# A change to a kernel

A Trainium2 kernel in raw Bass. Each change is traced through the code before it is run; then its result is given, and at the end why.

## The inputs

From the reference program:

~~~python
D_MODEL = 1024
BATCH = 1
SEQ = 256
DEPTH = 2
NSA_HEADS = 8
NSA_HEAD_DIM = 64
NSA_KV_HEADS = 2
NSA_GROUP = NSA_HEADS // NSA_KV_HEADS
NSA_WIDTH = NSA_HEADS * NSA_HEAD_DIM
KV_WIDTH = NSA_KV_HEADS * NSA_HEAD_DIM
CMP_LEN = 32
CMP_STRIDE = 16
CMP_HIDDEN = 256
SLC_LEN = 64
SLC_TOPN = 16
WINDOW = 512
Q_BLOCK = 128
RET_HEADS = 4
RET_HEAD_DIM = 128
RET_WIDTH = RET_HEADS * RET_HEAD_DIM
RET_CHUNK = 128
MEM_LEN = 256
MEM_HEADS = 4
MEM_HEAD_DIM = D_MODEL // MEM_HEADS
D_FF = 2816
EPS = 1e-6
NEG = -1e30
IN_SIZES = (NSA_WIDTH,
            KV_WIDTH, KV_WIDTH,
            KV_WIDTH, KV_WIDTH,
            KV_WIDTH, KV_WIDTH,
            NSA_HEADS * 3,
            RET_WIDTH, RET_WIDTH, RET_WIDTH, RET_WIDTH)
IN_WIDTH = sum(IN_SIZES)
IN_OFFSETS = tuple(int(o) for o in np.cumsum(IN_SIZES)[:-1])
CHUNK = 64
POOL_WIDTH = D_MODEL // 2
POOL_WINDOWS = (2, 4, 8, 16)
N_POOL_GROUPS = len(POOL_WINDOWS)
POOL_GROUP = POOL_WIDTH // N_POOL_GROUPS
HEAD_DIM = 64
def setup_inputs(seed=0):
    out = dict(first_inputs(seed))
    for name, value in second_inputs(seed + 1).items():
        if name != "x":
            out[name + "_2"] = value
    return out
def setup_inputs(seed=0):
    import zlib
    import numpy as np
    out = dict(_drawn_inputs(seed))
    spreads = {}
    factors = {'ffn1_post_g': 2.892,
     'ret_gn_g': 3.911,
     'xa_pre_g': 2.73,
     'ffn2_pre_g': 3.61,
     'ffn2_post_g': 4.885,
     'g_pre_mix_2': 3.092,
     'pool_scale_2': 5.69,
     'g_post_mix_2': 4.824,
     'g_pre_ffn_2': 4.545,
     'g_post_ffn_2': 5.03}
    for name, (base, spread) in spreads.items():
        noise = np.random.default_rng([zlib.crc32(name.encode()), seed]).standard_normal(out[name].shape)
        drawn = base * np.exp(spread * noise) if base else spread * noise
        out[name] = __import__('jax').numpy.asarray(drawn.astype(out[name].dtype))
    for name, factor in factors.items():
        out[name] = (out[name] * factor).astype(out[name].dtype)
    return out
~~~

## The kernel

This version passes the check below. Parts that the changes do not touch are left out, as marked.

~~~python
from contextlib import ExitStack
import numpy as np
import concourse.bass as bass
from concourse import mybir
F32 = mybir.dt.float32
F32R = mybir.dt.float32r
I32 = mybir.dt.int32
ALU = mybir.AluOpType
ACT = mybir.ActivationFunctionType
AX = mybir.AxisListType
T = 256
DM = 1024
# ... lines 13 to 24 left out
NSPLIT = 3
AHEAD = 2
NG = 2
NREG = 13312
# ... lines 29 to 34 stand in the diff
        self.n, self.value, self.counted = 0, {}, False
# ... lines 36 to 42 left out
    def at(self, *name):
        return self.sem, self.value[name] if self.counted else self.step
    def last(self):
# ... lines 46 to 49 left out
    def wait_ge(self, sem, value):
        if self.met.get(sem.name, 0) < value:
            self.met[sem.name] = value
            self.e.wait_ge(sem, value)
# ... lines 54 to 59 left out
def constants():
# ... lines 61 to 67 left out
    end = start + 31
# ... lines 69 to 108 left out
def weight_items(A):
# ... lines 110 to 113 left out
    for s, (kind, l, f) in enumerate(STAGES):
# ... lines 115 to 152 left out
        elif kind == "sparse":
            wi = A["w_in_2"][l, :, :]
            for k0, k1 in ((0, 3), (3, 6), (6, 8)):
                item(s, "index", rows(wi, k0, k1, 2048, 2632), k1 - k0, 584)
# ... lines 157 to 163 stand in the diff
            for j in range(18):
                if j < 16:
                    item(s, "ff1", rows(f1, 0, 8, 256 * j, 256 * j + 256), 8, 256)
                if j >= 2:
                    item(s, "ff2", rows(f2, 2 * j - 4, 2 * j - 2, 0, 1024), 2, 1024)
    return out
def gain_rows(A):
    out = []
    for s, (kind, l, f) in enumerate(STAGES):
# ... lines 173 to 177 left out
        name = {"ffn": f + "_pre_g", "hybrid": "mix_pre_g", "memory": "xa_pre_g", "sparse": "g_pre_mix_2",
                "relu": "g_pre_ffn_2"}[kind]
# ... lines 180 to 182 left out
            out.append(((s, "ret"), [(0, A["ret_gn_g"][l, :]), (512, A["nsa_out_g"][l, :])]))
# ... lines 184 to 189 stand in the diff
    for i, ((s, tag, c), src, k, n) in enumerate(items):
        if tag == "q_r" and not own:
            own, outs = True, 0
# ... lines 193 to 199 stand in the diff
    return place, before
def build(nc, A, out):
    ctx = ExitStack()
    with ctx:
# ... lines 204 to 207 left out
        RAW = sb("raw", NRAW * 2048)
# ... lines 209 to 221 left out
        R = sb("region", NREG)
# ... lines 223 to 226 left out
        PS = ctx.enter_context(nc.psum_tensor("ps", [128, 8, 512], F32))
# ... lines 228 to 255 left out
        R2 = {"ffn": R2F, "relu": R2F, "hybrid": R2H, "memory": R2M}
# ... lines 257 to 284 left out
        HN = R[:, 3072:4096].rearrange("p (m n) -> p m n", m=2)
        UP, UPB = PS[:, 0:2, 0:256], PS[:, 0:2, 256:512]
        GATE, GATEB = PS[:, 2:4, 0:256], PS[:, 2:4, 256:512]
# ... lines 288 to 294 stand in the diff
        kvT = R[:, 1024:2048]
# ... lines 296 to 337 left out
        U = R[:, 4352:5376]
# ... lines 339 to 347 left out
        sPT = [R[:, 5376:6400], R[:, 2048:3072]]
# ... lines 349 to 356 stand in the diff
        items = weight_items(A)
        number = {x[0]: i for i, x in enumerate(items)}
        place, before = home_of(items)
        homes = [(WHI[:, i * 2048:(i + 1) * 2048], WLO[:, i * 2048:(i + 1) * 2048]) for i in range(NSPLIT)]
# ... lines 361 to 383 left out
        def kind_of(s):
            return STAGES[s][0]
        FIRST = {"ffn": (("gate", 0), ("up", 0)), "relu": (("ff1", 0), ("ff1", 1)), "hybrid": (("v_r", 0), ("v_r", 1)),
                 "memory": (("wq", 0), ("wq", 1)), "sparse": (("index", 0), ("index", 1), ("index", 2))}
        BY_K = {"ffn": False, "relu": False, "hybrid": True, "memory": False, "sparse": True}
        def first_items(s):
            return [number[s, tag, c] for tag, c in FIRST[kind_of(s)]]
        def sync(e):
            q = Queue(e)
            def load(i):
                (s, tag, c), src, k, n = items[i]
                dst = raw_of(i).rearrange("p (k n) -> p k n", k=k)
                if i >= NRAW:
                    q.wait_ge(*dve.at("lo", i - NRAW))
                if tag != "q_n":
                    e.dma_start(dst, src).then_inc(*raw_in[i % NRAW].did(("raw", i)))
                    return
                for f in range(2):
                    for a in range(2):
                        c0 = 256 * a + 128 * c + 64 * f
                        o = dst[:, :, f * 128 + a * 64:f * 128 + a * 64 + 64]
                        e.dma_start(o, rows(src, 0, 8, c0, c0 + 64)).then_inc(*raw_in[i % NRAW].did(("raw", i)))
# ... lines 406 to 420 left out
        def gpsimd(e):
            q = Queue(e)
            def tt(o, a, b, op, *names):
                q.wait_ge(*pool.last())
                e.tensor_tensor(o, a, b, op).then_inc(*pool.did(*names))
# ... lines 426 to 460 left out
            def small_loads():
# ... lines 462 to 468 left out
                q.wait_ge(*pool.last())
                e.memset(SC[:, :], 0.0).then_inc(*pool.did(("sc",)))
                q.wait_ge(*pool.last())
                e.memset(PC[:, :], 0.0).then_inc(*pool.did(("pc",)))
            def ffn(s):
                relu = kind_of(s) == "relu"
                for j in range(2 if relu else 1, 15 if relu else 10):
                    if s == 0 and j == 1:
                        small_loads()
                    if s in (0, 4) and j == 5:
                        q.wait_ge(*dve.at("hidden", s, 0))
# ... lines 480 to 483 left out
                    q.wait_ge(*act.at("hidden_hi", s, j))
                    tt(HL[j % 2], H[:, j % 2, :], HH[j % 2].bitcast(F32), ALU.subtract, ("hidden", s, j))
            def hybrid(s):
                l = STAGES[s][1]
                q.wait_ge(*dve.at("hidden", s - 1, 10))
# ... lines 489 to 491 left out
                q.wait_ge(*pool.last())
# ... lines 493 to 522 left out
            def sparse(s):
                l = STAGES[s][1]
                q.wait_ge(*dve.at("hidden", s - 1, 15 if l else 10))
# ... lines 526 to 543 left out
                q.wait_ge(*pool.last())
# ... lines 545 to 549 left out
            q.wait_ge(*pool.last())
            e.memset(MHALF, -0.5).then_inc(*pool.did(("mhalf",)))
            q.wait_ge(*pool.last())
# ... lines 553 to 560 left out
        def scalar(e):
            q = Queue(e)
            at = {"split": 0}
            def put(o, i, f, *names, **kw):
                q.wait_ge(*act.last())
                e.activation(o, i, f, **kw).then_inc(*act.did(*names))
            def split_to(i):
                while at["split"] <= min(i, len(items) - 1):
                    n = at["split"]
                    at["split"] += 1
                    k, w = items[n][2:4]
                    raw, hi = raw_of(n), homes[place[n]][0]
                    q.wait_ge(*raw_in[n % NRAW].at("raw", n))
                    if before[n] is not None:
                        q.wait_ge(*pe.at("used", before[n]))
                    if place[n] == NSPLIT and memory_last(n) is not None:
                        q.wait_ge(*pe.at("used", memory_last(n)))
                    for h in range(2):
                        c = slice(h * k * w // 2, (h + 1) * k * w // 2)
                        put(hi[:, c], raw[:, c], ACT.Copy, ("hi", n, h))
            def take(s, tag, c, ahead=AHEAD):
                split_to(number[s, tag, c] + ahead)
            def square(o, i, ss, scale, *names):
                put(o, i, ACT.Square, *names, scale=scale, accum_out=ss)
# ... lines 585 to 590 stand in the diff
                    q.wait_ge(*pe.at("y", s - 1, m, n))
                    square(SQ[:, n * 512:n * 512 + 512], PS[:, 4 + 2 * m + n, :], pssq[:, 2 * m + n:2 * m + n + 1], scale, ("post_sq", s, m, n))
            def row_square(s, m):
                for h in range(2):
# ... lines 595 to 597 left out
                        q.wait_ge(*x_in[m].at("x", m))
# ... lines 599 to 614 stand in the diff
                    split_to(i1 + 1)
                halves(s, 1, 0, 2)
# ... lines 617 to 625 stand in the diff
                    q.wait_ge(*pe.at("first", s, m))
                    if relu:
                        q.wait_ge(*pool.at("r2", s, m))
                        put(G[:, m, :], PS[:, m, :], ACT.Relu, ("first_g", s, m), scale=r2[:, m:m + 1])
# ... lines 630 to 644 stand in the diff
                        z, zb = ff1_banks(j)
                        if j < 15:
                            put(Gv[j % 2], zb, ACT.Copy, ("zb", s, j))
                        take(s, "ff2", j - 2)
                    else:
# ... lines 650 to 659 left out
                        if j == 10:
                            split_to(number[s, "up", 10] + 3)
                        if j < 10:
                            take(s, "down", j - 1)
# ... lines 664 to 669 stand in the diff
                    put(HH[j % 2], H[:, j % 2, :], ACT.Copy, ("hidden_hi", s, j))
# ... lines 671 to 709 left out
            def hybrid(s):
                l = STAGES[s][1]
                for m in range(2):
                    q.wait_ge(*pe.at("first", s, m))
# ... lines 714 to 803 left out
            def memory(s):
# ... lines 805 to 808 left out
                def scores(c):
                    o = 2 * (c % 2)
                    q.wait_ge(*dve.at("ms_max", l, c))
                    for m in range(2):
                        put(mP[:, c, m, :], PS[:, c % 2, m * 256:(m + 1) * 256], ACT.Exp, ("ms_exp", l, c, m), scale=0.0625,
                            bias=nb[:, o + m:o + m + 1], accum_out=den[:, o + m:o + m + 1])
# ... lines 815 to 820 left out
                for m in range(2):
                    q.wait_ge(*pe.at("first", s, m))
# ... lines 823 to 843 left out
            def sparse(s):
                l = STAGES[s][1]
                def natural(banks, o, name):
                    q.wait_ge(*pe.at(name, l))
                    for m in range(2):
                        put(o[:, m * 512:(m + 1) * 512], PS[:, banks[m], :], ACT.Copy, (name, l) if m else (name, l, 0),
                            scale=r2[:, m:m + 1])
# ... lines 851 to 862 left out
                for m in range(2):
                    q.wait_ge(*pe.at("first", s, m))
# ... lines 865 to 879 left out
                q.wait_ge(*dve.at("score", l, 0))
# ... lines 881 to 884 left out
                natural((0, 1), V, "v")
                exps("s", l, 0, 128, sP, 1.0)
                exps("s", l, 1, 128, sP, 1.0)
# ... lines 888 to 895 stand in the diff
                exps("s", l, 2, 256, sP, 1.0)
                for a in range(2):
                    q.wait_ge(*pe.at("pooled", l, a))
# ... lines 899 to 913 stand in the diff
                {"ffn": ffn, "relu": ffn, "hybrid": hybrid, "memory": memory, "sparse": sparse}[kind_of(s)](s)
            for m in range(2):
                post_square(12, m)
        def vector(e):
            q = Queue(e)
            at = {"split": 0}
            def tt(o, a, b, op, *names):
                q.wait_ge(*dve.last())
                e.tensor_tensor(o, a, b, op).then_inc(*dve.did(*names))
            def ts(o, a, s1, s2, op0, op1=ALU.bypass, *names):
                q.wait_ge(*dve.last())
                e.tensor_scalar(o, a, s1, s2, op0, op1).then_inc(*dve.did(*names))
            def stt(o, a, s, b, op0, op1, *names):
                q.wait_ge(*dve.last())
                e.scalar_tensor_tensor(o, a, s, b, op0, op1).then_inc(*dve.did(*names))
            def cp(o, a, *names):
                q.wait_ge(*dve.last())
                e.tensor_copy(o, a).then_inc(*dve.did(*names))
            def red(o, a, op, *names):
                q.wait_ge(*dve.last())
                e.tensor_reduce(o, a, AX.X, op).then_inc(*dve.did(*names))
# ... lines 935 to 950 stand in the diff
# ... lines 951 to 953 left out
            def halves(s, m, half, bank):
                hi, lo = columns(ahv, m, half), columns(alv, m, half)
                q.wait_ge(*act.at("a_hi", s, m, half))
                tt(lo, PS[:, bank, :].rearrange("p (k n) -> p k n", k=4), hi.bitcast(F32), ALU.subtract, ("a", s, m, half))
# ... lines 958 to 971 left out
            def renew(s, m):
                q.wait_ge(*pool.at("post_root", s, m))
                for h in range(2):
                    c = tokens(m, h)
# ... lines 976 to 981 stand in the diff
# ... lines 982 to 984 left out
            def post(s, m):
                if s == 0:
                    q.wait_ge(*x_in[m].at("x", m))
# ... lines 988 to 1003 stand in the diff
                halves(s, 0, 1, 1)
                post(s, 1)
                mean_square(s, 0)
                split_to(i0 + 1)
# ... lines 1008 to 1018 left out
            def small_setup():
# ... lines 1020 to 1027 left out
                for n, shift in enumerate((0.0, 0.25 * TWO_PI)):
# ... lines 1029 to 1033 left out
                    ts(nrd, nrd, ROUND, None, ALU.subtract)
                    for c in (PI_A, PI_B, PI_C):
                        stt(ang, nrd, -c, ang, ALU.mult, ALU.add)
                    ts(ang, ang, shift, None, ALU.add)
# ... lines 1038 to 1043 stand in the diff
                    if relu:
                        tt(HN[:, m, :], G[:, m, :], G[:, m, :], ALU.mult, ("hn", s, m))
                    else:
                        stt(G[:, 2 + m, 0:256], G[:, m, 0:256], 1.0, PS[:, m, 0:256], ALU.add, ALU.mult)
# ... lines 1048 to 1064 stand in the diff
                            tt(Gv[j % 2], Gv[j % 2], z, ALU.add, ("ff1", s, j))
                            stt(Gv[j % 2], Gv[j % 2], 0.0, R2V, ALU.max, ALU.mult)
                        else:
                            q.wait_ge(*pe.at("ff1", s, j))
# ... lines 1069 to 1072 left out
                    else:
# ... lines 1074 to 1076 left out
                        take(s, "up", j)
                        q.wait_ge(*act.at("gb", s, j))
                        tt(Gv[j % 2], Gv[j % 2], GATE, ALU.add, ("gate", s, j))
                        tt(Gv[j % 2], Gv[j % 2], R2V, ALU.mult, ("gate_scaled", s, j))
# ... lines 1081 to 1087 stand in the diff
                        else:
                            take(s, "down", j - 1)
                            q.wait_ge(*act.at("ub", s, j))
                            tt(Gv[j % 2], Gv[j % 2], UP, ALU.add, ("up", s, j))
# ... lines 1092 to 1094 left out
                            positions()
# ... lines 1096 to 1101 stand in the diff
                take(s, "ff2" if relu else "down", 15 if relu else 10)
# ... lines 1103 to 1115 left out
            def hybrid(s):
                l = STAGES[s][1]
                take(s, "cmp", 0)
                q.wait_ge(*act.at("r2b", s))
# ... lines 1120 to 1210 left out
                for m in range(2):
                    for half in range(2):
                        hi, lo = columns(mhv, m, half), columns(mlv, m, half)
# ... lines 1214 to 1288 left out
            def memory(s):
                l = STAGES[s][1]
                def scores(c):
                    o = 2 * (c % 2)
                    q.wait_ge(*pe.at("ms", l, c))
                    red(mx[:, o:o + 2], PS[:, c % 2, :].rearrange("p (m n) -> p m n", m=2), ALU.max)
                    ts(nb[:, o:o + 2], mx[:, o:o + 2], -0.0625, None, ALU.mult, ALU.bypass, ("ms_max", l, c))
                    q.wait_ge(*act.at("ms_exp", l, c, 1))
                    rcp(den[:, o:o + 2], den[:, o:o + 2])
                    for m in range(2):
                        ts(mP[:, c, m, :], mP[:, c, m, :], den[:, o + m:o + m + 1], None, ALU.mult, ALU.bypass, ("ms", l, c, m))
                def outs(c):
                    q.wait_ge(*act.at("mo_hi", l, c))
                    hi, lo = ahv[:, 2 * c:2 * c + 2, :], alv[:, 2 * c:2 * c + 2, :]
# ... lines 1303 to 1307 left out
                q.wait_ge(*act.at("r2b", s))
# ... lines 1309 to 1324 left out
            def sparse(s):
# ... lines 1326 to 1332 left out
                def score(m):
# ... lines 1334 to 1339 left out
                def select(m):
                    w = 128 * (m + 1)
                    sc = SCO[:, m * 128:m * 128 + w]
                    for _ in range(8):
                        q.wait_ge(*dve.last())
                        e.max(top8, sc).then_inc(*dve.did())
                        q.wait_ge(*dve.last())
# ... lines 1347 to 1382 left out
                head(2)
# ... lines 1384 to 1406 stand in the diff
                {"ffn": ffn, "relu": ffn, "hybrid": hybrid, "memory": memory, "sparse": sparse}[kind_of(s)](s)
            for m in range(2):
                post(12, m)
        def tensor(e):
# ... lines 1411 to 1423 left out
            def weights(i):
                q.wait_ge(*dve.at("lo", i))
                return halves_of(i)
            def blocks(s, m, half, bank):
                for k in range(4):
                    c = m * DM + (half * 4 + k) * 128
                    turned(PS[:, bank, k * 128:(k + 1) * 128], XN[:, c:c + 128], 128, *([("a_turned", s, m, half)] if k == 3 else []))
            def turn_tokens(s, m, half):
                if s < 12:
                    q.wait_ge(*dve.at("xn", s, m, half))
                    blocks(s, m, half, 2 * m + half)
            def turn(s):
                it, by_k = first_items(s), BY_K[kind_of(s)]
                def scales():
                    for m in range(2):
                        q.wait_ge(*pool.at("r2", s, m))
                        turned(PS[:, 7, m * 128:(m + 1) * 128], r2[:, m:m + 1].broadcast_to([128, 128]), 128, *([("r2_turned", s)] if m else []))
                parts = [(i, n, kk) for i, n in enumerate(it) for kk in range(items[n][2])]
                def product(m, ahead):
                    for x, (i, n, kk) in enumerate(parts):
# ... lines 1444 to 1450 left out
                        hi, lo = weights(n)
# ... lines 1452 to 1454 left out
                        for o, c in outs:
                            names = []
                            if kk == nk - 1 and c.stop == w:
                                names = [("used", n)] if m else []
                                names += [("first", s, m)] if n == it[-1] else []
                            three(o, ahv[:, k, ms], alv[:, k, ms], hi[:, kk, c], lo[:, kk, c], k == 0, k == 7, *names)
                if s == 0:
# ... lines 1462 to 1469 stand in the diff
                    c = slice(f * 128, (f + 1) * 128)
                    three(o, hi[:, k, c], lo[:, k, c], xh[:, k, :], xl[:, k, :], k == 0, k == 7, *(names if k == 7 else ()))
            def up(s, tag, c, bank, *names, n=2):
                i = number[s, tag, c]
                hi, lo = weights(i)
                for f in range(n):
                    up_tile(hi, lo, f, bank, f, ahv, alv, *((("used", i), *names) if f == n - 1 else ()))
            def wide(i, f, bank, *names):
                hi, lo = weights(i)
                c = slice(f * 128, (f + 1) * 128)
                for k in range(8):
                    mm(PS[:, bank, :], hi[:, k, c], axv[:, k, :], k == 0, False)
                for k in range(8):
                    mm(PS[:, bank, 0:256], lo[:, k, c], ahv[:, k, :], False, k == 7, *(names if k == 7 else ()))
            def wide_pair(i, first, second, *names):
                wide(i, *first)
                wide(i, *second, ("used", i), *names)
            def narrow_pair(i, first, second, *names):
                hi, lo = weights(i)
                up_tile(hi, lo, *first, 0, ahv, alv)
                up_tile(hi, lo, *second, 0, ahv, alv, ("used", i), *names)
            def down_half(w, ah, al, m, kk, n, start, stop, *names):
                hi, lo = w
# ... lines 1493 to 1500 left out
            def last_downs(s, its, acts, waits, hook=None):
                for x, (i, m, kk, n) in enumerate(LAST):
# ... lines 1503 to 1508 left out
                    end = i == 1 and kk == 1
# ... lines 1510 to 1512 left out
            def eight(s, tag, order, waits, betweens=(), hook=None):
# ... lines 1514 to 1520 left out
                last_downs(s, its, acts, lambda i, m: waits(order[2 + i], m), hook)
            def turned_pair(src, bank, f0, *names):
                for f in range(2):
                    for m in range(2):
                        turned(PS[:, bank, f * 256 + m * 128:f * 256 + (m + 1) * 128], src[:, m, (f0 + f) * 128:(f0 + f + 1) * 128], 128,
                               *(names if (f, m) == (1, 1) else ()))
# ... lines 1527 to 1533 left out
                turned(PS[:, 2, 128:130], pos_row, 2, ("pos",))
# ... lines 1535 to 1557 stand in the diff
                        if j >= 2:
# ... lines 1559 to 1562 left out
                        if j == 1:
                            q.wait_ge(*dve.at("hn", s, 1))
# ... lines 1565 to 1567 left out
                            q.wait_ge(*dve.at("hidden", s, 0))
                            wide(i, 0, 0, ("used", i), ("up", s, 1))
                        else:
                            q.wait_ge(*dve.at("up", s, j - 1))
# ... lines 1572 to 1576 left out
                    if relu or j < 10:
                        q.wait_ge(*hidden(n))
# ... lines 1579 to 1582 left out
            def natural_part(s, tag, c, banks, w, *names):
                i = number[s, tag, c]
                hi, lo = weights(i)
                for kk in range(4):
                    k = 4 * c + kk
                    for m in range(2):
                        ms = slice(m * 128, (m + 1) * 128)
                        end = (("used", i), *names) if (kk, m) == (3, 1) else ()
                        three(PS[:, banks[m], 0:w], ahv[:, k, ms], alv[:, k, ms], hi[:, kk, :], lo[:, kk, :], k == 0, k == 7, *end)
            def natural(s, tag, banks, w, *names):
                for c in range(2):
                    natural_part(s, tag, c, banks, w, *(names if c else ()))
            def memory_piece(s, p):
                l = STAGES[s][1]
                if p < 8:
                    c, f = p // 2, p % 2
                    i = number[s, "wk", c]
                    hi, lo = weights(i)
# ... lines 1601 to 1606 left out
                hi, lo = weights(i)
# ... lines 1608 to 1610 left out
                for kk in range(4):
                    k = 4 * c + kk
                    end = (("memory", l, p), *([("used", i)] if m else [])) if kk == 3 else ()
                    three(PS[:, 3, :], mhv[:, k, ms], mlv[:, k, ms], hi[:, kk, :], lo[:, kk, :], k == 0, k == 7, *end)
            def hybrid(s):
# ... lines 1616 to 1731 left out
                def scores(u):
                    m, g, br = HUNITS[u]
                    w, b = 128 * (m + 1), 4 + 2 * (u % 2)
                    if u >= 2:
                        q.wait_ge(*dve.at("h_shift", l, u - 2, 3))
                    elif u == 1:
                        q.wait_ge(*dve.at("ret_centred", l))
                    for i in range(4):
                        mm(PS[:, b + i // 2, (i % 2) * 256:(i % 2) * 256 + w], qT[g * 64:g * 64 + 64, i, m * 128:(m + 1) * 128],
                           kvv[g * 64:g * 64 + 64, 2 * br, 0:w], True, True, *([("h_scores", l, u)] if i == 3 else []))
# ... lines 1742 to 1784 left out
            def memory(s):
                l = STAGES[s][1]
                def scores(c):
                    q.wait_ge(*(dve if c >= 2 else act).at("mq", l, c))
                    if c >= 2:
                        q.wait_ge(*act.at("ms_exp", l, c - 2, 1))
                    for m in range(2):
                        for k in range(2):
                            mm(PS[:, c % 2, m * 256:(m + 1) * 256], mqv[:, 2 * c + k, m * 128:(m + 1) * 128], mkv[:, 2 * c + k, :], k == 0, k == 1,
                               *([("ms", l, c)] if (m, k) == (1, 1) else []))
# ... lines 1795 to 1821 left out
                hi, lo = weights(i)
                up_tile(hi, lo, 0, 3, 0, ahv, alv)
                scores(0)
                up_tile(hi, lo, 1, 3, 1, ahv, alv, ("used", i), ("mq", l, 3))
# ... lines 1826 to 1839 left out
            def sparse(s):
# ... lines 1841 to 1854 left out
                def scores(u):
                    m, g = SUNITS[u]
                    w, b = 128 * (m + 1), SBANK[u]
                    for i in range(4):
                        r, c = slice((i % 2) * 64, (i % 2) * 64 + 64), (i // 2) * 256
                        mm(PS[:, b + i % 2, c:c + w], sqT[r, 2 * g + i // 2, m * 128:(m + 1) * 128], skT[r, 2 * g + i // 2, 0:w], True, True,
                           *([("s_scores", l, u)] if i == 3 else []))
# ... lines 1862 to 1868 left out
                def values(u):
# ... lines 1870 to 1874 left out
                    for i in range(4):
                        h = 4 * g + 2 * (i % 2) + i // 2
# ... lines 1877 to 1890 stand in the diff
                q.wait_ge(*pool.at("ik_rope", l))
# ... lines 1892 to 1906 left out
                natural_part(s, "v", 1, (0, 1), 512, ("v", l))
                q.wait_ge(*act.at("index", l, 1))
                q.wait_ge(*act.at("skT", l, 1))
# ... lines 1910 to 1925 stand in the diff
                        o = PS[:, MEANBANK[a], (g % 2) * 256:(g % 2) * 256 + 256]
# ... lines 1927 to 1958 stand in the diff
                {"ffn": ffn, "relu": ffn, "hybrid": hybrid, "memory": memory, "sparse": sparse}[kind_of(s)](s)
# ... lines 1960 to 1989 left out
~~~

## The check

Each version is built for the chip and then run in the instruction-level simulator with its race detector on. The run must end, and the outputs must be finite and agree with the reference within bounds. A version can fail by a data race, a semaphore race, a deadlock, NaN or inf, wrong values, a read of memory that it has not written, or a refusal by the build. The simulator fills memory that was never written with NaN and refuses most reads of bytes that still belong to an earlier tile. The race detector takes semaphore waits and drains, with what follows from them, as order. Queue order serves between TensorE's matmuls and transposes, except in the row-tile case below; on another engine it does not order a compute instruction's write after an earlier compute instruction's read, whatever the distance. It also counts as data races, when nothing orders them, two engines on one PSUM bank and 32-partition quadrant, reads included; two matmuls from different row tiles of one tiling mode into one bank and quadrant; and two Pool instructions in which different Q7 cores both read or both write the same 16 partitions, the cores being counted from each operand's start partition. A wait on an engine's compute instruction covers its earlier compute instructions. Most reads of SBUF or PSUM bytes last written under another tensor's name are refused, padding included.

## Change 1, to the kernel above

~~~diff
--- before.py
+++ after.py
@@ -29,6 +29,7 @@
 LAST = tuple((0, m, kk, n) for m in range(2) for kk in range(2) for n in range(2))
 LAST = LAST[:4] + tuple((1, 0, kk, n) for n in range(2) for kk in range(2)) + LAST[4:] + tuple(
     (1, 1, kk, n) for n in range(2) for kk in range(2))
+OUT2 = (2, 3, 0, 1)
 class Done:
     def __init__(self, sem, step=1):
         self.sem, self.step = sem, step
@@ -157,7 +158,7 @@
             for tag, c0, n in (("q", 512, 512), ("k", 1024, 512), ("v", 1536, 512), ("u", 0, 512)):
                 for c in range(2):
                     item(s, tag, rows(wi, 4 * c, 4 * c + 4, c0, c0 + n), 4, n)
-            for c in range(4):
+            for c in OUT2:
                 item(s, "w_out2", rows(A["w_out_2"][l, :, :], 2 * c, 2 * c + 2, 0, 1024), 2, 1024)
         else:
             f1, f2 = A["w_ff1_2"][l, :, :], A["w_ff2_2"][l, :, :]
@@ -184,6 +185,9 @@
     out.append(((12, "post"), [(0, A["g_post_ffn_2"][1, :])]))
     return out
 def home_of(items):
+    def released(i):
+        (s, tag, c) = items[i][0]
+        return i + (2 if c < 2 else -2) if tag == "w_out2" else i
     place, before = [], []
     taken = [None] * (NSPLIT + 1)
     own, outs = False, 0
@@ -193,7 +197,7 @@
         if own and tag == "w_out":
             outs += 1
             own = outs < 3
-        p = min(range(NSPLIT if own else NSPLIT + 1), key=lambda j: -1 if taken[j] is None else taken[j])
+        p = min(range(NSPLIT if own else NSPLIT + 1), key=lambda j: -1 if taken[j] is None else released(taken[j]))
         place.append(p)
         before.append(taken[p])
         taken[p] = i
@@ -288,7 +292,7 @@
         Gv = [G[:, i, :].rearrange("p (f n) -> p f n", f=2) for i in range(4)]
         Hv = [H[:, i, :].rearrange("p (f n) -> p f n", f=2) for i in range(2)]
         def ff1_banks(j):
-            return (UP, UPB) if j % 2 else (GATE, GATEB)
+            return (GATE, GATEB) if j % 2 else (UP, UPB)
         HH = [HHI[:, i * 512:(i + 1) * 512] for i in range(2)]
         HL = [HLO[:, i * 512:(i + 1) * 512] for i in range(2)]
         qT = R[:, 0:1024].rearrange("p (k n) -> p k n", k=4)
@@ -349,8 +353,8 @@
         RL = [R[:, 6656:7680].rearrange("p (b a n) -> p b a n", b=4, a=2),
               R[:, 11136:13184].rearrange("p (b a n) -> p b a n", b=4, a=2)]
         SUNITS = [(m, g) for m in range(2) for g in range(2)]
-        SBANK, STURN, SVALUE = (4, 6, 6, 0), ((2,), (3,), (2, 3), (2, 3)), (4, 4, 0, 1)
-        MEANBANK, POOLBANK, TILEBANK = (5, 2), (3, 5), (2, 1)
+        SBANK, STURN, SVALUE = (4, 6, 6, 0), ((0,), (1,), (2, 3), (2, 3)), (4, 4, 0, 1)
+        MEANBANK, POOLBANK, TILEBANK = (6, 7), (2, 3), (5, 1)
         cosv = COS.rearrange("p (m j) -> p m j", m=2)
         sinv = SIN.rearrange("p (m j) -> p m j", m=2)
         rt = [XN[:, i * 144:(i + 1) * 144] for i in range(4)]
@@ -585,6 +589,9 @@
             def halves(s, m, half, bank, *names):
                 q.wait_ge(*pe.at("a_turned", s, m, half))
                 put(columns(ahv, m, half), PS[:, bank, :].rearrange("p (k n) -> p k n", k=4), ACT.Copy, ("a_hi", s, m, half))
+            def scales(s):
+                q.wait_ge(*pe.at("r2_turned", s))
+                put(R2[kind_of(s)], PS[:, 7, 0:256], ACT.Copy, ("r2b", s))
             def post_square(s, m, columns=(0, 1)):
                 scale = 1.0 / (32.0 * TIMES[s])
                 for n in columns:
@@ -599,16 +606,18 @@
                     square(SQ[:, h * 512:h * 512 + 512], X[:, tokens(m, h)], xssq[:, 2 * m + h:2 * m + h + 1], 1.0 / 32, ("pre_sq", s, m, h))
             def turn(s):
                 i0, i1 = first_items(s)[-2:]
-                if s:
+                if s == 0:
+                    split_to(0)
+                elif kind_of(s - 1) != "sparse":
                     post_square(s, 0)
-                else:
-                    split_to(0)
                 halves(s, 0, 0, 0)
                 if s:
                     post_square(s, 1, (0,))
                 halves(s, 0, 1, 1)
                 if s:
                     post_square(s, 1, (1,))
+                if s:
+                    split_to(i0 + 1)
                 row_square(s, 0)
                 split_to(i0 + 1)
                 if s:
@@ -617,9 +626,8 @@
                 halves(s, 1, 1, 3)
                 row_square(s, 1)
                 split_to(i1 + 1)
-                if kind_of(s) != "sparse":
-                    q.wait_ge(*pe.at("r2_turned", s))
-                    put(R2[kind_of(s)], PS[:, 7, 0:256], ACT.Copy, ("r2b", s))
+                if kind_of(s) not in ("sparse", "relu"):
+                    scales(s)
             def ffn(s):
                 relu = kind_of(s) == "relu"
                 for m in range(2):
@@ -630,15 +638,18 @@
                     else:
                         q.wait_ge(*pool.at("r2h", s, m))
                         put(G[:, m, 0:256], PS[:, m, 0:256], ACT.Tanh, ("first_g", s, m), scale=r2h[:, m:m + 1])
+                if relu:
+                    scales(s)
+                    split_to(first_items(s)[-1] + 2)
                 def first_hidden(i):
                     q.wait_ge(*pe.at("first_turned", s, i))
-                    put(HH[i], PS[:, i, :], ACT.Copy, ("hidden_hi", s, i))
+                    put(HH[i], PS[:, 2 + i if relu else i, :], ACT.Copy, ("hidden_hi", s, i))
                 for j in range(2 if relu else 1, 16 if relu else 11):
                     if relu:
-                        take(s, "ff1", j)
                         if j == 2:
                             first_hidden(0)
                             first_hidden(1)
+                        take(s, "ff1", j)
                         if j >= 4:
                             q.wait_ge(*dve.at("h", s, j - 2))
                         q.wait_ge(*pe.at("ff1", s, j))
@@ -664,6 +675,8 @@
                             q.wait_ge(*pe.at("up", s, j))
                             q.wait_ge(*dve.at("silu", s, j))
                             put(Gv[j % 2], UPB, ACT.Copy, ("ub", s, j))
+                    if j == 15:
+                        split_to(number[s, "ff2", 15] + 1)
                     q.wait_ge(*dve.at("h", s, j))
                     if j >= 2:
                         q.wait_ge(*pe.at("down", s, j - 2))
@@ -888,8 +901,9 @@
                 turned(0)
                 turned(1)
                 take(s, "u", 1)
-                natural((0, 1), U, "u")
-                q.wait_ge(*dve.at("score", l, 1))
+                take(s, "w_out2", 0)
+                natural((2, 3), U, "u")
+                halves(s + 0.5, 0, 1, TILEBANK[0])
                 for a in range(2):
                     q.wait_ge(*pe.at("means", l, a))
                     put(DT[:, a * 512:a * 512 + 512], PS[:, MEANBANK[a], :], ACT.Copy, ("means", l, a))
@@ -899,15 +913,13 @@
                     for g in (2 * a, 2 * a + 1):
                         put(ahv[:, g, :], PS[:, POOLBANK[a], (g % 2) * 256:(g % 2) * 256 + 256], ACT.Copy,
                             ("pooled", l, g), scale=PSC[:, l * 4 + g:l * 4 + g + 1])
-                halves(s + 0.5, 0, 1, TILEBANK[0])
+                take(s, "w_out2", 1)
                 turned(2)
                 exps("s", l, 3, 256, sP, 1.0)
-                take(s, "w_out2", 0)
                 turned(3)
-                take(s, "w_out2", 1)
-                split_to(number[s, "w_out2", 1] + 3)
+                post_square(s + 1, 0)
+                take(s, "w_out2", 2)
                 halves(s + 0.5, 1, 1, TILEBANK[1])
-                take(s, "w_out2", 2)
                 take(s, "w_out2", 3)
             for s in range(12):
                 turn(s)
@@ -935,16 +947,15 @@
             def rcp(o, a, *names):
                 q.wait_ge(*dve.last())
                 e.reciprocal(o, a).then_inc(*dve.did(*names))
-            def split_to(i):
-                while at["split"] <= min(i, len(items) - 1):
-                    n = at["split"]
+            def split_to(i, halves=2):
+                while at["split"] < 2 * min(i, len(items) - 1) + halves:
+                    n, h = at["split"] // 2, at["split"] % 2
                     at["split"] += 1
                     k, w = items[n][2:4]
                     raw, (hi, lo) = raw_of(n), homes[place[n]]
-                    for h in range(2):
-                        c = slice(h * k * w // 2, (h + 1) * k * w // 2)
-                        q.wait_ge(*act.at("hi", n, h))
-                        tt(lo[:, c], raw[:, c], hi[:, c].bitcast(F32), ALU.subtract, *([("lo", n)] if h else []))
+                    c = slice(h * k * w // 2, (h + 1) * k * w // 2)
+                    q.wait_ge(*act.at("hi", n, h))
+                    tt(lo[:, c], raw[:, c], hi[:, c].bitcast(F32), ALU.subtract, *([("lo", n)] if h else []))
             def take(s, tag, c, ahead=AHEAD):
                 split_to(number[s, tag, c] + ahead)
             def gain_here(s, which):
@@ -976,6 +987,8 @@
                     stt(X[:, c], XN[:, c], r1[:, m:m + 1], X[:, c], ALU.mult, ALU.add, ("x", s, m, h))
                     if s < 12:
                         weighted(s, m, h)
+                        if m and not h:
+                            split_to(first_items(s)[-1] if kind_of(s) == "sparse" else 0)
             def weighted(s, m, h):
                 g, c = gain_here(s, "pre"), tokens(m, h)
                 names = [("xn", s, m, h)]
@@ -988,16 +1001,19 @@
                     weighted(s, m, 0)
                     weighted(s, m, 1)
                     return
+                weigh(s, m)
+                renew(s, m)
+            def weigh(s, m):
                 post_weigh(s, m, 0)
                 post_var(s, m)
                 post_weigh(s, m, 1)
-                renew(s, m)
             def mean_square(s, m):
                 q.wait_ge(*act.at("pre_sq", s, m, 1))
                 ts(qm[:, m:m + 1], xssq[:, 2 * m:2 * m + 1], xssq[:, 2 * m + 1:2 * m + 2], EPS, ALU.add, ALU.add, ("q", s, m))
             def turn(s):
                 i0, i1 = first_items(s)[-2:]
-                post(s, 0)
+                if not s or kind_of(s - 1) != "sparse":
+                    post(s, 0)
                 if s == 0:
                     split_to(0)
                 halves(s, 0, 0, 0)
@@ -1038,6 +1054,8 @@
                     ts(ang, ang, 3.14159, -3.14159, ALU.min, ALU.max, ("angle", n))
             def ffn(s):
                 relu = kind_of(s) == "relu"
+                if relu:
+                    split_to(first_items(s)[-1] + 2)
                 q.wait_ge(*act.at("r2b", s))
                 for m in range(2):
                     q.wait_ge(*act.at("first_g", s, m))
@@ -1048,17 +1066,17 @@
                         stt(HN[:, m, 0:256], G[:, 2 + m, 0:256], r2h[:, m:m + 1], PS[:, m, 256:512], ALU.mult, ALU.mult, ("hn", s, m))
                 def first_hidden(i):
                     q.wait_ge(*act.at("hidden_hi", s, i))
-                    tt(HL[i], PS[:, i, :], HH[i].bitcast(F32), ALU.subtract, ("hidden", s, i))
+                    tt(HL[i], PS[:, 2 + i if relu else i, :], HH[i].bitcast(F32), ALU.subtract, ("hidden", s, i))
                 def slot_free(j):
                     if j >= (4 if relu else 3):
                         q.wait_ge(*pool.at("hidden", s, j - 2))
                 for j in range(2 if relu else 1, 16 if relu else 11):
                     hf = H[:, j % 2, :]
                     if relu:
-                        take(s, "ff1", j)
                         if j == 2:
                             first_hidden(0)
                             first_hidden(1)
+                        take(s, "ff1", j)
                         z, zb = ff1_banks(j)
                         if j < 15:
                             q.wait_ge(*act.at("zb", s, j))
@@ -1081,7 +1099,6 @@
                         q.wait_ge(*act.at("g", s, j))
                         stt(G[:, 2 + j % 2, :], G[:, 2 + j % 2, :], 1.0, G[:, j % 2, :], ALU.add, ALU.mult, ("silu", s, j))
                         if j == 10:
-                            split_to(number[s, "up", 10] + 3)
                             slot_free(j)
                             q.wait_ge(*pe.at("up", s, j))
                             stt(Hv[j % 2], Gv[2 + j % 2], 0.5, UP, ALU.mult, ALU.mult, ("h", s, j))
@@ -1096,6 +1113,7 @@
                         if s == 0 and j == 3:
                             small_setup()
                     if j == (15 if relu else 10):
+                        split_to(number[s, "ff2", 15] + 1 if relu else number[s, "up", 10] + 3, halves=2 if relu else 1)
                         q.wait_ge(*act.at("hidden_hi", s, j))
                         tt(HL[j % 2], hf, HH[j % 2].bitcast(F32), ALU.subtract, ("hidden", s, j))
                 take(s, "ff2" if relu else "down", 14 if relu else 9)
@@ -1384,23 +1402,24 @@
                 out(0)
                 out(1)
                 take(s, "u", 0)
+                halves(s + 0.5, 0, 1, TILEBANK[0])
                 take(s, "u", 1)
+                take(s, "w_out2", 0)
                 for a in range(2):
                     for g in (2 * a, 2 * a + 1):
                         q.wait_ge(*act.at("pooled", l, 2 * a + 1))
                         stt(alv[:, g, :], PS[:, POOLBANK[a], (g % 2) * 256:(g % 2) * 256 + 256], PSC[:, l * 4 + g:l * 4 + g + 1],
                             ahv[:, g, :].bitcast(F32), ALU.mult, ALU.subtract, ("pooled", l, g))
-                halves(s + 0.5, 0, 1, TILEBANK[0])
                 head(3)
+                take(s, "w_out2", 1)
                 turned(2)
-                take(s, "w_out2", 0)
                 out(2)
                 turned(3)
-                take(s, "w_out2", 1)
-                split_to(number[s, "w_out2", 1] + 3)
+                weigh(s + 1, 0)
+                renew(s + 1, 0)
+                take(s, "w_out2", 2)
                 out(3)
                 halves(s + 0.5, 1, 1, TILEBANK[1])
-                take(s, "w_out2", 2)
                 take(s, "w_out2", 3)
             for s in range(12):
                 turn(s)
@@ -1462,8 +1481,16 @@
                     turn_tokens(0, 0, 0)
                     turn_tokens(0, 0, 1)
                 count = len(parts)
-                product(0, {count * 11 // 16: lambda: turn_tokens(s, 1, 0), count * 7 // 8: lambda: turn_tokens(s, 1, 1)})
-                product(1, {count - 1: scales} if kind_of(s) != "sparse" else {})
+                ahead = [{}, {}]
+                if kind_of(s) != "sparse":
+                    ahead[1][count - 1] = scales
+                ahead[0][count * 3 // 4 if by_k else 11] = lambda: turn_tokens(s, 1, 0)
+                if by_k:
+                    ahead[1][0] = lambda: turn_tokens(s, 1, 1)
+                else:
+                    ahead[0][14] = lambda: turn_tokens(s, 1, 1)
+                for m in range(2):
+                    product(m, ahead[m])
             def up_tile(hi, lo, f, bank, half, xh, xl, *names):
                 o = PS[:, bank, half * 256:(half + 1) * 256]
                 for k in range(8):
@@ -1535,23 +1562,28 @@
             def ffn(s):
                 relu = kind_of(s) == "relu"
                 def first_hidden(i):
-                    turned_pair(HN, i, 2 * i, ("first_turned", s, i))
+                    turned_pair(HN, 2 + i if relu else i, 2 * i, ("first_turned", s, i))
                 def hidden(n):
                     if n < (2 if relu else 1) or n == (15 if relu else 10):
                         return dve.at("hidden", s, n)
                     return pool.at("hidden", s, n)
                 for j in range(2 if relu else 1, 16 if relu else 11):
                     if relu:
-                        q.wait_ge(*dve.at("hn", s, 1))
                         if j >= 4:
                             q.wait_ge(*dve.at("ff1", s, j - 2))
                         elif j == 3:
                             q.wait_ge(*dve.at("hidden", s, 1))
-                        b = 0 if j % 2 else 2
-                        (wide_pair if j < 15 else narrow_pair)(number[s, "ff1", j], (0, b), (1, b + 1), ("ff1", s, j))
+                        b = 2 if j % 2 else 0
                         if j == 2:
+                            i = number[s, "ff1", 2]
+                            q.wait_ge(*act.at("first_g", s, 0))
+                            wide(i, 0, b)
+                            q.wait_ge(*dve.at("hn", s, 1))
                             first_hidden(0)
                             first_hidden(1)
+                            wide(i, 1, b + 1, ("used", i), ("ff1", s, 2))
+                        else:
+                            (wide_pair if j < 15 else narrow_pair)(number[s, "ff1", j], (0, b), (1, b + 1), ("ff1", s, j))
                         n = j - 2
                         i = number[s, "ff2", n]
                     else:
@@ -1877,14 +1909,14 @@
                         for k in range(m + 1):
                             mm(PS[:, SVALUE[u], o * 256 + i * 64:o * 256 + (i + 1) * 64], sPT[o][:, (k * 4 + i) * 128:(k * 4 + i + 1) * 128],
                                V[:, k * 512 + h * 64:k * 512 + (h + 1) * 64], k == 0, k == m, *([("s_values", l, u)] if (i, k) == (3, m) else []))
-                def out_part(c, m, first):
-                    i = number[s, "w_out2", c]
+                def out_part(x, m, first=False, last=False, ahead={}):
+                    i, c = number[s, "w_out2", x], OUT2[x]
                     w = weights(i)
-                    order = [(kk, n) for n in range(2) for kk in range(2)] if c == 3 else [(kk, n) for kk in range(2) for n in range(2)]
-                    for x, (kk, n) in enumerate(order):
-                        if c == 3 and m and x % 2:
-                            turn_tokens(s + 1, 0, x // 2)
-                        end = c == 3 and kk == 1
+                    order = [(kk, n) for n in range(2) for kk in range(2)] if last else [(kk, n) for kk in range(2) for n in range(2)]
+                    for p, (kk, n) in enumerate(order):
+                        if p in ahead:
+                            ahead[p]()
+                        end = last and kk == 1
                         down_half(w, ahv[:, 2 * c:2 * c + 2, :], alv[:, 2 * c:2 * c + 2, :], m, kk, n, first and kk == 0, end,
                                   *([("used", i)] if m and kk and n else []), *([("y", s, m, n)] if end else []))
                 natural(s, "q", (2, 3), 512, ("q", l))
@@ -1910,16 +1942,19 @@
                 scores(0)
                 scores(1)
                 q.wait_ge(*act.at("v", l))
-                natural_part(s, "u", 0, (0, 1), 512)
+                natural_part(s, "u", 0, (2, 3), 512)
                 turn_scores(0)
                 turn_scores(1)
                 q.wait_ge(*dve.at("s_shift", l, 1, 1))
                 scores(2)
                 values(0)
                 values(1)
-                natural_part(s, "u", 1, (0, 1), 512, ("u", l))
+                natural_part(s, "u", 1, (2, 3), 512, ("u", l))
+                scores(3)
+                q.wait_ge(*dve.at("s_out", l, 1))
+                blocks(s + 0.5, 0, 1, TILEBANK[0])
                 q.wait_ge(*act.at("u", l))
-                scores(3)
+                q.wait_ge(*dve.at("s_shift", l, 2, 1))
                 q.wait_ge(*region_in.at("pool", l))
                 for a in range(2):
                     for g in (2 * a, 2 * a + 1):
@@ -1927,32 +1962,30 @@
                         mm(o, U[:, g * 128:(g + 1) * 128], PM[:, g * 384:g * 384 + 256], True, False)
                         mm(o[:, 128:256], U[:, 512 + g * 128:512 + (g + 1) * 128], PM[:, g * 384 + 256:g * 384 + 384], False, True,
                            *([("means", l, a)] if g % 2 else []))
+                q.wait_ge(*dve.at("a", s + 0.5, 0, 1))
+                out_part(0, 0, first=True)
                 for a in range(2):
                     q.wait_ge(*act.at("means", l, a))
                     for g in (2 * a, 2 * a + 1):
                         mm(PS[:, POOLBANK[a], (g % 2) * 256:(g % 2) * 256 + 256], WP[:, g * 128:(g + 1) * 128], DT[:, g * 256:(g + 1) * 256], True,
                            True, *([("pooled", l, a)] if g % 2 else []))
-                q.wait_ge(*act.at("means", l, 1))
-                q.wait_ge(*dve.at("s_out", l, 1))
-                blocks(s + 0.5, 0, 1, TILEBANK[0])
+                out_part(1, 0)
                 q.wait_ge(*dve.at("pooled", l, 3))
-                out_part(0, 0, True)
-                q.wait_ge(*dve.at("a", s + 0.5, 0, 1))
+                out_part(2, 0)
                 turn_scores(2)
-                out_part(1, 0, False)
+                out_part(2, 1, first=True)
                 q.wait_ge(*dve.at("s_shift", l, 3, 1))
                 values(2)
                 turn_scores(3)
-                out_part(0, 1, True)
+                out_part(3, 0, last=True)
                 values(3)
-                out_part(1, 1, False)
-                out_part(2, 0, False)
-                q.wait_ge(*dve.at("s_out", l, 3))
-                blocks(s + 0.5, 1, 1, TILEBANK[1])
-                out_part(3, 0, False)
+                def last_tile():
+                    q.wait_ge(*dve.at("s_out", l, 3))
+                    blocks(s + 0.5, 1, 1, TILEBANK[1])
+                out_part(3, 1, ahead={2: last_tile})
                 q.wait_ge(*dve.at("a", s + 0.5, 1, 1))
-                out_part(2, 1, False)
-                out_part(3, 1, False)
+                out_part(0, 1)
+                out_part(1, 1, last=True, ahead={1: lambda: turn_tokens(s + 1, 0, 0), 3: lambda: turn_tokens(s + 1, 0, 1)})
             q.wait_ge(*const_in["ident"].at("in"))
             for s in range(12):
                 turn(s)
~~~

### Trace

1. Hunks in order.
- `OUT2 = (2, 3, 0, 1)`: order in which the w_out2 rows are loaded. `home_of` gains `released`, which changes home choice.
- `ff1_banks` and PE `b`: parity swapped. Even j now uses banks 0,1 and odd j banks 2,3. First turned pairs of relu move to banks 2,3.
- `STURN`, `MEANBANK`, `POOLBANK`, `TILEBANK`: new PSUM banks; u goes to (2,3).
- ScalarE: `scales` moves into `ffn` for relu; splits move; sparse tail reordered; `post_square(s+1, 0)` pulled into sparse.
- VectorE: half-item splits, a split inside `renew`, `weigh` factored out, sparse tail reordered.
- TensorE: `ahead` places, relu j=2 reordered, `out_part` reordered, `last_tile` introduced.

2. Do item numbers and rows agree? The "index" items carry no explicit number, so `item` numbers by call. Item x of w_out2 then holds rows of c=`OUT2[x]`, and `out_part` reads `i, c = number[s, "w_out2", x], OUT2[x]` with `ahv[:, 2*c:2*c+2]`. Row blocks and activations match.

3. Homes. Call w0's item i. Use order ends: w2 at out_part(2,1), w3 at (3,1), w0 at (0,1), w1 at (1,1). `released` gives w0→i+2, w1→i+3, w2→i, w3→i+1, the same order. With four homes and v0,v1,u0,u1 in A to D: w0..w3 in A..D, ff1 0→C (before w2), ff1 1→D (w3), ff1 2→A (w0), ff2 0→B (w1), ff1 3→C (ff1 0). Scalar's `take(w_out2, 2)` splits ff1 0 and needs w2 used. `take(w_out2, 3)` needs w3 used, issued after `last_tile`.

4. Is there a cycle in the sparse tail? TensorE: out_part(3,0,last) posts y(s,0,n). Scalar: turned(3), `post_square(s+1,0)`, split of ff1 0, `halves(s+0.5,1,1,1)`. VectorE: turned(3), weigh, renew(s+1,0), take w2, out(3), halves. TensorE: values(3), out_part(3,1) with `last_tile` waiting s_out(l,3). VectorE's renew needs post_root, whose square needs only y(s,0). Out(3) then needs values(3), which needs turned(3) on both engines. No wait points back. `turn_tokens(s+1,0,0)` at p=1 of out_part(1,1) finds xn already issued by VectorE.

5. Accumulation. m=0 runs x=0(first),1,2,3(last); m=1 runs 2(first),3,0,1(last). Start is `first and kk == 0`, stop is `last and kk == 1`. In last order (0,0),(1,0),(0,1),(1,1), y is named for each n and `used` falls at kk=n=1, the final instruction. All four blocks enter once per m.

6. Banks 0,1 in sparse. v is read by ACT under `q.wait_ge(*act.at("v", l))`; then turn_scores(0) takes 0 and turn_scores(1) takes 1. scores(3) writes 0,1 before the act "u" wait: are the turned copies read? values(0) and values(1) consume sPT, so their operands are those copies; the wait itself stands in lines 1870 to 1874, left out. With data present for the matmul, bank reads have ended. values(2) and values(3) follow `s_shift(l,3,1)`. `last_tile` in bank 1 and the s+1 tokens in 0,1 follow s_out(l,3) and a(s+0.5,1,1).

7. Banks 2,3. u part 0 writes them after act "v", which covers ACT's earlier reading of q. Other readers would sit in lines 881 to 884, left out. Pool matmuls come after act "u"; turn_scores(2) after `dve.at("pooled", l, 3)`, with ACT's pooled read behind that wait; turn_scores(3) after values(2).

8. Banks 4 to 7. Means in 6,7 overwrite scores(2); the added `s_shift(l,2,1)` stands before them. The tile in bank 5 follows s_out(l,1), and out_part(0,0) into 4,5 waits a(s+0.5,0,1), whose VectorE subtraction waited a_hi. m=1 parts into 6,7 come after `act.at("means", l, 1)`. No bank is shared by two engines unordered.

9. Removed wait on `score(l,1)` before DT is written. The means matmuls wait s_shift(l,2,1). VectorE issues head(2), the m=1 unit, which needs the selection from score(1); if that call is ahead of it, as its data need demands, the order reaches ACT through "means". The calls themselves are left out.

10. ahv overwritten early? `halves(s+0.5,0,1)` waits a_turned, issued after u part 1, and the Trainium skill's TensorE page has matmuls finishing in program order. Next-stage halves write m=0 columns while only m=1 parts remain. XN m=0, rewritten by weigh, was last read by the bank-5 blocks; VectorE passed a_hi for it.

11. Relu start. `wide(i, 0, 0)` waits first_g(s,0), so ACT has left bank 0. Bank 1 is written after `hn(s,1)`, which waited first_g(s,1). HN goes to banks 2,3; j=3 writes those after hidden(s,1), j=4 writes 0,1 after dve ff1 2, which waited zb. j=15 is odd, banks 2,3, and VectorE takes z from `ff1_banks`; its own lines 1069 to 1072 are left out.

12. r2b later: bank 7 is read by `scales` after first_g. VectorE waits r2b before hn, and TensorE's first ff2 comes after hn, so the bank-7 write is ordered. VectorE's early `split_to(ff1 1 + 2)` needs hi of ff2 0, which scalar issues right after scales; scales needs product(1), whose weights were split at the end of `sparse`. No cycle.

13. Half splits. `at["split"] < 2*min(...) + halves` counts halves; "lo" is named on h=1 only, so TensorE never sees a half. For j=10, `halves=1` is finished by the next `take(down, 9)`. At j=15 of the last stage the minimum clamps to the final item. In `renew`, `split_to(0)` is a no-op; for sparse, index 2 is split after xn(s,1,0), and scalar's hi for it follows only post_square(1,1), already due.

14. `ahead`: 16 parts give 11 and 14 as before. For 8 parts they move to 6 and product(1) x=0: turn_tokens(s,1,1) waits xn(s,1,1), which needs nothing from product(1).

15. Skips for stage after sparse match on both engines: scalar's `elif kind_of(s - 1) != "sparse"` and VectorE's `if not s or ...`. The gain loads and SQ's location are left out.

16. Weighing: no fault appears in the printed lines. The riskiest new access is scores(3) into banks 0,1 ahead of act "u", closed by the sPT dependence of `values(1)`; next is means into 6,7, closed by `q.wait_ge(*dve.at("s_shift", l, 2, 1))`. Forecast: the version should pass, with the residue in bank reads or aliases in unseen lines.

Verdict before the run: it passes the check (chance of passing: 77 in 100).

### Result

The version passed the check. It also gave the right result on a Trainium2 chip.

## Why change 1 passed

A near version deadlocked:

~~~text
DeadlockException: Deadlock detected!
simulate(): machine quiescent with 40 timeline(s) still parked — deadlock:
  core 0 I-1126: parked on SemWait { wait: SyncWait { sync_type: semaphore, id: 102, ant_name: Some("dve_done"), wait_mode: sem_ge_imm, wait_value: Some(1314), wait_reg: None }, receive_overhead_ns: 8 }
  core 0 I-17708: parked on SemWait { wait: SyncWait { sync_type: semaphore, id: 102, ant_name: Some("dve_done"), wait_mode: sem_ge_imm, wait_value: Some(1307), wait_reg: None }, receive_overhead_ns: 29 }
~~~

From that version to this one:

~~~diff
--- before.py
+++ after.py
@@ -186,4 +186,7 @@
     return out
 def home_of(items):
+    def released(i):
+        (s, tag, c) = items[i][0]
+        return i + (2 if c < 2 else -2) if tag == "w_out2" else i
     place, before = [], []
     taken = [None] * (NSPLIT + 1)
@@ -195,5 +198,5 @@
             outs += 1
             own = outs < 3
-        p = min(range(NSPLIT if own else NSPLIT + 1), key=lambda j: -1 if taken[j] is None else taken[j])
+        p = min(range(NSPLIT if own else NSPLIT + 1), key=lambda j: -1 if taken[j] is None else released(taken[j]))
         place.append(p)
         before.append(taken[p])
~~~

The near version breaks at the weight homes at the end of `sparse`. Call item w_out2 0 number i. The four w_out2 items take four homes, and TensorE finishes them in the order 2, 3, 0, 1. `released` ranks them i+2, i+3, i, i+1, so ff1 0 takes the home of w_out2 2.

With `AHEAD = 2`, `take(s, "w_out2", 2)` splits ff1 0. ScalarE then waits at `q.wait_ge(*pe.at("used", before[n]))` for w_out2 2, finished in `out_part(2, 1, first=True)`, ahead of everything TensorE still needs from that split.

The near version ranks homes by plain item number, so ff1 0 takes the home of w_out2 0, finished only in `out_part(0, 1)`. That stands behind `last_tile`, which waits for `dve.at("s_out", l, 3)`. VectorE issues `out(3)` after its own `take(s, "w_out2", 2)`, which waits for ScalarE's "hi" of ff1 0. ScalarE waits for TensorE, TensorE for VectorE, and VectorE for ScalarE.

The message shows I-1126 and I-17708 parked on `dve_done` at 1314 and 1307 without naming their operations; one is likely that `s_out` wait. The rule comes from the code: a home's reuse must wait only on a use that does not itself need, even through another engine, what the waiting engine issues after that wait.

The trace in hindsight. The forecast was right. Step 3 decided it: it worked out the homes under `released` and found that ff1 0 waits for w_out2 2, not 0; step 4 then found no wait pointing back. Step 16 names `scores(3)` as the riskiest access, not the home choice that deadlocked the near version. Step 9's closing remark is too wide: the call `head(2)` is printed, after the left-out lines 1347 to 1382, and only the score and select calls are missing. 

Steps 6, 7, 9, 11 and 15 rested partly on left-out lines: the waits in `values`, other readers of banks 2 and 3, the `score(1)` call, the last ff1 read, and SQ's location. Step 13's `take(down, 9)` needs item numbers that are not printed. The pass settles these for the simulator's run, and the chip run gave the right result.

To carry over. When a change reorders the uses of weights that share homes, check that home choice follows the order of last use, and trace each early split's "used" wait against what the using engine still needs.
